# A change to a kernel

A Trainium2 kernel in raw Bass. Each change is traced through the code before it is run; then its result is given, and at the end why.

## The inputs

From the reference program:

~~~python
D_MODEL = 1024
BATCH = 1
SEQ = 256
DEPTH = 1
HEAD_DIM = 64
N_HEADS_MOBA = 8
N_HEADS_SB = 8
MOBA_WIDTH = N_HEADS_MOBA * HEAD_DIM
SB_WIDTH = N_HEADS_SB * HEAD_DIM
N_BRANCHES = 2
IN_WIDTH = 3 * MOBA_WIDTH + 3 * SB_WIDTH + N_BRANCHES * D_MODEL
MOBA_BLOCK = 256
MOBA_TOPK = 3
MOBA_Q_CHUNK = 16
SB_Q_BLOCK = 128
D_FF = 2816
CONV_WIDTH = 3
REL_BUCKETS = 32
REL_MAX_DIST = 128
NORM_EPS = 1e-6
NEG_INF = -1e30
DEPTH_2 = 2
GRID_W = 64
CTX_LEN = 256
EPS = 1e-6
A_WIDTH = D_MODEL // 2
A_CONV_W = 31
B_GROUPS = 4
B_WIDTH = D_MODEL // 2
B_GROUP_DIM = B_WIDTH // B_GROUPS
C_WIDTH = D_MODEL // 2
C_CONV_W = 3
N_Q_HEADS = (D_MODEL // 2) // HEAD_DIM
N_KV_HEADS = max(N_Q_HEADS // 4, 1)
Q_GROUP = N_Q_HEADS // N_KV_HEADS
ATT_WIDTH = N_Q_HEADS * HEAD_DIM
KV_WIDTH = N_KV_HEADS * HEAD_DIM
WINDOW = 128
BLOCK = 128
ROPE_BASE = 10000.0
NEG_INF_2 = -1e30
EVEN_IN = 3 * A_WIDTH + 2 * B_WIDTH
EVEN_MIX = A_WIDTH + B_WIDTH
ODD_MIX = C_WIDTH + ATT_WIDTH
def setup_inputs(seed=0):
    out = dict(first_inputs(seed))
    for name, value in second_inputs(seed + 1).items():
        if name != "x":
            out[name + "_2"] = value
    return out
def setup_inputs(seed=0):
    import zlib
    import numpy as np
    out = dict(_drawn_inputs(seed))
    spreads = {}
    factors = {'b_conv': 4.628,
     'ctx_2': 16.248,
     'c_ctx_2': 7.575,
     'e_norm_2': 8.0,
     'e_b_mod_2': 5.238,
     'e_a_conv_b_2': 8.0,
     'e_a_ln_g_2': 8.0,
     'e_a_ln_b_2': 8.0,
     'e_a_pw_b_2': 8.0,
     'o_norm_2': 7.673,
     'o_b_mod_2': 3.637,
     'o_sink_2': 8.0,
     'final_norm_2': 8.43}
    for name, (base, spread) in spreads.items():
        noise = np.random.default_rng([zlib.crc32(name.encode()), seed]).standard_normal(out[name].shape)
        drawn = base * np.exp(spread * noise) if base else spread * noise
        out[name] = __import__('jax').numpy.asarray(drawn.astype(out[name].dtype))
    for name, factor in factors.items():
        out[name] = (out[name] * factor).astype(out[name].dtype)
    return out
~~~

## The kernel

This version passes the check below. Parts that the changes do not touch are left out, as marked.

~~~python
import numpy as np
from contextlib import ExitStack
import concourse.bass as bass
from concourse import mybir
F32 = mybir.dt.float32
F32R = mybir.dt.float32r
BF16 = mybir.dt.bfloat16
ALU = mybir.AluOpType
ACT = mybir.ActivationFunctionType
AX_X = mybir.AxisListType.X
P = 128
T = 256
D = 1024
KT = D // P
HD = 64
NH = 8
FF_STEPS = 11
CHUNK = 2048
RAW = 4
SPL = 3
EPS = 1e-6
NEG = -1e30
BIG = 3.0e38
QK = 0.125
LIN_QKV, LIN_GATE, LIN_BR, LIN_OUT, LIN_FFN = 0, 12, 20, 24, 28
LIN_EIN = LIN_FFN + 3 * FF_STEPS
LIN_PW = LIN_EIN + 10
LIN_EOUT = LIN_PW + 1
LIN_OIN = LIN_EOUT + 4
LIN_OOUT = LIN_OIN + 13
N_LIN = LIN_OOUT + 4
OIN_CHUNK = {u: c for c, u in enumerate((0, 1, 2, 4, 5, 7, 8, 10, 12, 14))}
MOD_FIRST = 8
N_MOD = 48
LIN_OPEN = 1
ADA_SC_M, ADA_SH_M, ADA_GT_M, ADA_SH_F, ADA_SC_F, ADA_GT_F = 0, 4, 8, 12, 16, 20
E_SC, E_SH, E_GT, O_SC, O_SH, O_GT = 24, 28, 32, 36, 40, 44
CONV_W = 31
CONV_VECTOR = {2: [(0, 0, 13)], 3: [(0, 13, 25)], 4: [(0, 25, 31), (2, 0, 4)], 5: [(2, 4, 16)], 6: [(2, 16, 28)],
               7: [(2, 28, 31), (3, 0, 14)], 8: [(3, 14, 31)]}
CONV_SCALAR = {2: [(1, 0, 7)], 3: [(1, 7, 14)], 4: [(1, 14, 21)], 5: [(1, 21, 28)], 6: [(1, 28, 31), (3, 0, 6)],
               7: [(3, 6, 17)], 8: [(3, 17, 28)], 9: [(3, 28, 31)]}
PRODS = 3
def stream_order():
    order = [("lin", 0)] + [("mod", m) for m in range(MOD_FIRST)]
    m = MOD_FIRST
    for j in range(LIN_BR + 2):
# ... lines 48 to 66 left out
ORDER = stream_order()
RAW_OF_LIN = [0] * N_LIN
RAW_OF_MOD = [0] * N_MOD
for _r, (_kind, _n) in enumerate(ORDER):
    (RAW_OF_LIN if _kind == "lin" else RAW_OF_MOD)[_n] = _r
VEC_SIZES = [("mod_bias", 4 * N_MOD), ("g_mix", 8), ("g_ffn", 8), ("g_final", 8),
# ... lines 73 to 75 left out
VEC = {}
# ... lines 77 to 80 left out
N_VEC = _at
# ... lines 82 to 86 left out
def mod_col(m, t, v):
    return 4 * m + 2 * t + v
def build(nc, xs_d, cond_d, vec_d, rel_d, w_d, fw_d, c0_d, c1_d, c2_d, c3_d, diff_d, out_d):
    ctx = ExitStack()
    with ctx:
        def sb(name, shape, dt=F32):
            return ctx.enter_context(nc.sbuf_tensor(name, shape, dt))
        sems = {}
        def sem(name):
            if name not in sems:
                sems[name] = ctx.enter_context(nc.semaphore(name))
            return sems[name]
# ... lines 99 to 103 left out
        g_hi = sb("g_hi", [P, 2, T], F32R)
        g_lo = sb("g_lo", [P, 2, T], F32R)
# ... lines 106 to 115 left out
        arena = sb("arena", [P, 10496])
        att = sb("att", [P, 7 * 384])
        rstd = sb("rstd", [P, 2 * T])
        bank = [ctx.enter_context(nc.psum_tensor(f"bank{i}", [P, 512], F32)) for i in range(4)]
        wide = ctx.enter_context(nc.psum_tensor("wide", [P, 4, 512], F32))
# ... lines 121 to 128 left out
        TREV = 3
# ... lines 130 to 137 left out
        cv = arena[:, 3072:3584].rearrange("p (t n) -> p t n", n=T)
# ... lines 139 to 144 left out
        UW = T + 30
# ... lines 146 to 168 left out
        def col(name, i):
            return vec[:, bass.ds(VEC[name] + i, 1)]
        def modc(m, t, v=0):
            return modv[:, mod_col(m, t, v):mod_col(m, t, v) + 1]
        def shift_col(base, k, v=0):
            return modc(base + k // 2, k % 2, v)
        def conv_part(t, k, engine):
            acc, src = conv[:, t, :].rearrange("p (s n) -> p s n", s=2), u_pad[:, t, :, k:k + T]
            if t == 3:
                s = 0 if engine == "vector" else 1
                acc, src = acc[:, s, :], src[:, s, :]
            return acc, src
        def mod_row(base, v):
            return modv[:, 4 * base:4 * base + 16].rearrange("p (k v) -> p k v", v=2)[:, :, v]
        class Steps:
            def __init__(self, eng, name):
                self.eng, self.sem, self.base, self.off = eng, sem(name), 0, 0
            def mark(self, ins):
                self.base += 1
                ins.then_inc(self.sem, 1)
            def value(self):
                return self.off + self.base
            def wait(self):
                self.eng.wait_ge(self.sem, self.value())
            def enter(self, i, per):
                self.off, self.per, self.start = i * per, per, self.base
            def leave(self, count):
                assert self.base - self.start == self.per, (self.base, self.start, self.per)
                self.base = self.start + self.per * count
                self.off = 0
        NORMS = {"mix": (0, 0, 0, (ADA_SH_M, 0), 0), "even_ctx": (1, 1, 24, (E_SH, 1), 24),
# ... lines 200 to 202 left out
        def square_tmp(name):
            return gain_sq if name == "odd_ctx" else norm_tmp
        def squares_before(n):
            return KT * (n + (n > 3))
        block = ctx.enter_context(nc.Block())
        @block.sync
        def _(sp):
            def load(r, slot, freed=None):
                if freed is not None:
                    sp.wait_ge(sem("lo_done" if freed[0] == "lin" else "mod_done"), freed[1] + 1)
                src = w_d[bass.ds(r, 1), :, :].rearrange("a p n -> (a p) n")
                sp.dma_start(raw[:, slot, :], src).then_inc(sem(f"arrived{slot}"), 16)
# ... lines 215 to 232 left out
                sp.dma_start(out_d[:, 4 * half:4 * half + 4, :], xs[:, 4 * half:4 * half + 4, 0:T]).then_inc(sem("stored"), 16)
            sp.wait_ge(sem("stored"), 32)
        @block.gpsimd
        def _(pool):
            pool.memset(zeros[:, :], 0.0).then_inc(sem("zeros_set"), 1)
            for h in range(NH):
                pool.wait_ge(sem("sb_ln"), h + 1)
                pool.wait_ge(sem("sb_relu"), h + 1)
                nc.gpsimd.tensor_tensor(sb_r, sb_r, sb_t, ALU.add).then_inc(sem("sb_sum"), 1)
                pool.wait_ge(sem("sb_sum"), h + 1)
                nc.gpsimd.tensor_tensor(sb_r, sb_r, past, ALU.mult).then_inc(sem("sb_kept"), 1)
            def product(c):
                pool.wait_ge(sem("gelu_done"), c + 1)
                pool.wait_ge(sem("value_conv"), c + 1)
                nc.gpsimd.tensor_tensor(cv, cv, cg, ALU.mult).then_inc(sem("ffn_mult"), 1)
            product(0)
            with pool.Fori(0, FF_STEPS - 1) as i:
                product(i + 1)
            pool.wait_ge(sem("ffn_down_evac"), 8)
            pool.memset(u_pad[:, :, :, 0:15], 0.0).then_inc(sem("pads_set"), 1)
            pool.memset(u_pad[:, :, :, 15 + T:UW], 0.0).then_inc(sem("pads_set"), 1)
            n = 0
            for t in (1, 3):
                pool.wait_ge(sem("conv_opened"), 1 if t == 1 else 2)
                for k in range(1, CONV_W):
                    acc, _ = conv_part(t, k, "scalar")
                    pool.wait_ge(sem("prod_ready"), n + 1)
                    if n:
                        pool.wait_ge(sem("prod_used"), n)
                    prod = conv_prod[n % PRODS]
                    prod = prod.rearrange("p (s n) -> p s n", s=2) if t == 1 else prod[:, 0:T]
                    nc.gpsimd.tensor_tensor(acc, acc, prod, ALU.add).then_inc(sem("prod_used"), 1)
                    n += 1
            for g in range(4):
                pool.wait_ge(sem("y_b_raw"), g + 1)
                pool.wait_ge(sem("ein_evac"), 10)
                nc.gpsimd.tensor_tensor(y_b[:, g, :], y_b[:, g, :], sgate[:, 4 + g, :], ALU.mult).then_inc(sem("y_b"), 1)
        @block.scalar
        def _(act):
# ... lines 272 to 278 left out
            def split(j, slot=None, rslot=None, arrived=None):
                if isinstance(j, int):
                    if j >= N_LIN:
                        return
                    r = RAW_OF_LIN[j]
                    slot, rslot, arrived = j % SPL, r % RAW, 16 * (r // RAW + 1)
                act.wait_ge(sem(f"arrived{rslot}"), arrived)
                if not isinstance(j, int) or j >= SPL:
                    act.wait_ge(sem("lin_done"), LIN_OPEN + j - (SPL - 1))
                nc.scalar.copy(w_hi[:, slot, :], raw[:, rslot, :]).then_inc(sem("hi_done"), 1)
            preloads = []
            def preload(func):
                preloads.append(func)
                c = 39 + len(preloads)
                me.mark(nc.scalar.activation(small[:, c:c + 1], eps_col, func))
            def squares(name, ready):
                n, s = NORMS[name][:2]
                preload(ACT.Ln)
                for k in range(KT):
                    for sname, v in ready(k):
                        act.wait_ge(sem(sname), v)
                    nc.scalar.activation(square_tmp(name)[:, k, :], xs[:, k, s * T:(s + 1) * T],
                                         ACT.Square).then_inc(sem("squares"), 1)
            def rstd_of(name):
                n, s = NORMS[name][:2]
                act.wait_ge(sem("sumsq"), n + 1)
                out = rstd[:, s * T:(s + 1) * T]
                me.mark(nc.scalar.activation(out, bank[2 + s][:, s * T:(s + 1) * T], ACT.Ln, bias=EPS_AP, scale=1.0 / D))
                me.wait()
                nc.scalar.activation(out, out, ACT.Exp, scale=-0.5).then_inc(sem("rstd_ready"), 1)
            def shift_hi(name):
                n, s, _, (sh, v), before = NORMS[name]
                for k in range(KT):
                    act.wait_ge(sem("normed"), before + k + 1)
                    nc.scalar.activation(h_hi[:, k, s * T:(s + 1) * T], norm_tmp[:, k, :], ACT.Identity,
                                         bias=shift_col(sh, k, v), scale=1.0).then_inc(sem("norm_hi"), 1)
            eps_col = small[:, 63:64]
            eps2_col = small[:, 59:60]
            EPS_AP = eps_col
# ... lines 318 to 325 left out
            def load_trev(h):
                act.dma_start(trev[:, h % TREV, :], bass.AP(diff_d.tensor, 384 * h, [[1, P], [1, T]])
                              ).then_inc(sem(f"trev_loaded{h % TREV}"), 16)
# ... lines 329 to 336 left out
            with act.Fori(0, 2) as i:
                for n in range(6):
                    j = 6 * i + n
                    r_ahead = MOD_FIRST + 4 * ((n + 2) // 3) + (n + 2) % 3
                    split(j + 2, (n + 2) % SPL, r_ahead % RAW, 32 * i + 16 * (r_ahead // RAW + 1))
                    act.wait_ge(sem("lin_done"), LIN_OPEN + j + 1)
                    nc.scalar.copy(proj[:, bass.ds(j, 1), :].rearrange("p a n -> p (a n)"),
                                   bank[n % 2][:, :]).then_inc(sem("proj_evac"), 1)
# ... lines 345 to 390 left out
                    act.wait_ge(sem("lin_done"), LIN_OPEN + j + 1)
# ... lines 392 to 419 left out
            def conv_first(which, dst, c):
                for t in range(2):
                    tile = 2 * c + t + (22 if which else 0)
                    nc.scalar.activation(dst[:, t, :], bank[which][:, t * T:(t + 1) * T], ACT.Identity,
                                         bias=col("b_conv", tile), scale=col("w_conv", 88 + tile)).then_inc(sem("tap2"), 1)
            split(LIN_FFN + 2)
            act.wait_ge(sem("lin_done"), LIN_OPEN + LIN_FFN + 1)
            conv_first(0, cv, 0)
            split(LIN_FFN + 3)
            act.wait_ge(sem("lin_done"), LIN_OPEN + LIN_FFN + 2)
# ... lines 430 to 433 left out
            nc.scalar.copy(g_hi[:, :, :], cv).then_inc(sem("g_hi_done"), 1)
# ... lines 435 to 438 left out
                act.wait_ge(sem("lin_done"), LIN_OPEN + j + 1)
                act.wait_ge(sem("g_lo_done"), i + 1)
                conv_first(0, cv, i + 1)
                split(j + 3, (j0 + 3) % SPL, (r0 + 4) % RAW, 16 * i + 16 * ((r0 + 4) // RAW + 1))
                act.wait_ge(sem("lin_done"), LIN_OPEN + j + 2)
# ... lines 444 to 448 left out
                act.wait_ge(sem("lin_done"), LIN_OPEN + j + 3)
                nc.scalar.copy(g_hi[:, :, :], cv).then_inc(sem("g_hi_done"), 1)
# ... lines 451 to 470 left out
            def chunk_banks(i):
                b = 2 * (i % 2)
                return wide[:, b:b + 2, :]
            def fourier_evac(g):
                for s in range(2):
                    act.wait_ge(sem("four_a"), 2 * g + s + 1)
                    if g:
                        act.wait_ge(sem("four_b"), g)
                    nc.scalar.copy(four[s], bank[2 * s][:, :]).then_inc(sem("four_ready"), 1)
            def fourier_out(g):
                act.wait_ge(sem("four_b"), g + 1)
                nc.scalar.copy(y_b[:, g, :], bank[1][:, :]).then_inc(sem("y_b_raw"), 1)
            n_prod = 0
            for i in range(10):
                split(LIN_EIN + i + 2)
                for t, k0, k1 in CONV_SCALAR.get(i, ()):
                    act.wait_ge(sem("glu_done"), 1 if t == 1 else 2)
                    act.wait_ge(sem("pads_set"), 2)
                    for k in range(k0, k1):
# ... lines 490 to 500 left out
                        n_prod += 1
                act.wait_ge(sem("lin_done"), LIN_OPEN + LIN_EIN + i + 1)
                src = chunk_banks(i)
                if i < 4 and i % 2 == 0:
# ... lines 505 to 540 left out
            for t in range(4):
                act.wait_ge(sem("y_a"), t + 1)
                nc.scalar.copy(h_hi[:, 4 + t, :], ln_tmp[:, t, :]).then_inc(sem("y_hi"), 1)
            act.wait_ge(sem("lin_done"), LIN_OPEN + LIN_PW + 1)
            for t in range(4):
                act.wait_ge(sem("y_b"), t + 1)
# ... lines 547 to 557 left out
            for i in range(3):
                j = LIN_OIN + i
                split(j + 2)
                act.wait_ge(sem("lin_done"), LIN_OPEN + j + 1)
                if i < 2:
                    nc.scalar.copy(q_raw[:, 512 * i:512 * (i + 1)], wide[:, i, :]).then_inc(sem("q_raw"), 1)
# ... lines 564 to 567 left out
            def window_pt(u):
                act.wait_ge(sem("wt_done"), u + 1)
                if u >= 2:
                    act.wait_ge(sem("wpv_done"), u - 1)
                nc.scalar.copy(w_pt[u % 2], bank[2 + u % 2][:, :]).then_inc(sem("wpt_ready"), 1)
            for u in range(18):
# ... lines 574 to 582 left out
                                         accum_out=small[:, 32 + 2 * (u % 2):33 + 2 * (u % 2)]).then_inc(sem("wexp"), 1)
                    t, b = (u // 2) % 4, u // 8
                    nc.scalar.activation(small[:, 33 + 2 * (u % 2):34 + 2 * (u % 2)], nb, ACT.Exp, scale=1.0,
                                         bias=col("sink", t + 4 * b)).then_inc(sem("wexp"), 1)
                if c is not None:
                    act.wait_ge(sem("lin_done"), LIN_OPEN + LIN_OIN + 3 + c + 1)
                    src = wide[:, c % 2, :].rearrange("p (t n) -> p t n", n=T)
                    if c < 4 and c % 2 == 0:
                        nc.scalar.copy(ccx[:, c:c + 2, 1:1 + T], src).then_inc(sem("oin_evac"), 1)
                    elif c in (4, 5):
                        nc.scalar.copy(cb[:, 2 * c - 8:2 * c - 6, :], src).then_inc(sem("oin_evac"), 1)
                    elif c >= 6:
                        nc.scalar.copy(cg_ag[:, 2 * (c - 6):2 * (c - 6) + 2, :], src).then_inc(sem("oin_evac"), 1)
                if 1 <= u < 17:
                    window_pt(u - 1)
            for half in range(2):
                g = cg_ag[:, 4 * half:4 * half + 4, :]
                nc.scalar.activation(g, g, ACT.Silu).then_inc(sem("silu_gates"), 1)
            act.wait_ge(sem("y_c"), 1)
            nc.scalar.copy(h_hi[:, 0:4, 0:T], y_c).then_inc(sem("yo_hi"), 1)
            act.wait_ge(sem("y_d"), 1)
            nc.scalar.copy(h_hi[:, 4:8, 0:T], rot_tmp.rearrange("p (t n) -> p t n", n=T)).then_inc(sem("yo_hi"), 1)
            for i in range(4):
                split(LIN_OOUT + i + 2)
            squares("last", lambda k: [("oout_evac", k + 1)])
            rstd_of("last")
        @block.vector
        def _(dve):
            me = Steps(dve, "dve_steps")
            def mod(m, rslot, arrived, j, slot, both=None):
                if both is None:
# ... lines 614 to 618 left out
                if not isinstance(j, int) or j >= SPL:
                    dve.wait_ge(sem("lin_done"), LIN_OPEN + j - (SPL - 1))
                if not isinstance(m, int) or m:
                    dve.wait_ge(sem("mod_done"), m)
# ... lines 623 to 631 left out
            def mods_before(j):
                r, mods = RAW_OF_LIN[j] - 1, []
                while r > MOD_FIRST and ORDER[r][0] == "mod":
                    mods.insert(0, ORDER[r][1])
                    r -= 1
                return mods
            def mod_static(m, j):
                r = RAW_OF_MOD[m]
                mod(m, r % RAW, 16 * (r // RAW + 1), j, j % SPL)
            def split(j, slot=None, rslot=None, mod_before=None, done=0):
                if isinstance(j, int):
                    if j >= N_LIN:
                        return
                    slot, rslot = j % SPL, RAW_OF_LIN[j] % RAW
                if isinstance(j, int):
                    for mod_before in mods_before(j)[done:]:
                        mod_static(mod_before, j)
                    mod_before = (mods_before(j) or [None])[-1]
                if mod_before is not None:
                    dve.wait_ge(sem("mod_done"), mod_before + 1)
                dve.wait_ge(sem("hi_done"), j + 1)
                nc.vector.tensor_tensor(w_lo[:, slot, :], raw[:, rslot, :], w_hi[:, slot, :].bitcast(F32),
                                        ALU.subtract).then_inc(sem("lo_done"), 1)
            def coefficients(at, gain, scale_cols):
                nc.vector.scalar_tensor_tensor(coef[:, at:at + 8], scale_cols, 1.0, vec[:, VEC[gain]:VEC[gain] + 8],
                                               ALU.add, ALU.mult).then_inc(sem("coef_ready"), 1)
            batches = []
            def mod_bias(m0, m1):
                one = m0 < E_SC or m0 >= O_GT
                dve.wait_ge(sem("mod_done"), m1)
                a, b = 4 * m0, 4 * m1
                dst, bias = modv[:, a:b], vec[:, VEC["mod_bias"] + a:VEC["mod_bias"] + b]
                if one:
                    dst, bias = (z.rearrange("p (c v) -> p c v", v=2)[:, :, 0] for z in (dst, bias))
                nc.vector.tensor_tensor(dst, dst, bias, ALU.add).then_inc(sem("mod_biased"), 1)
                batches.append(m1)
                dve.wait_ge(sem("mod_biased"), len(batches))
            def norm(name, coefs_before, scale=None, rstd_of=None):
# ... lines 670 to 674 left out
                for k in range(KT + 2):
# ... lines 676 to 679 left out
                    if k >= 2:
                        dve.wait_ge(sem("norm_hi"), before + k - 1)
                        nc.vector.scalar_tensor_tensor(h_lo[:, k - 2, s * T:(s + 1) * T], norm_tmp[:, k - 2, :],
                                                       shift_col(sh, k - 2, v),
                                                       h_hi[:, k - 2, s * T:(s + 1) * T].bitcast(F32),
                                                       ALU.add, ALU.subtract).then_inc(sem("norm_lo"), 1)
            nc.vector.memset(rel[32:33, :], 1.0).then_inc(sem("rel_one"), 1)
            nc.vector.memset(small[:, 59:60], EPS * EPS).then_inc(sem("eps_set"), 1)
# ... lines 688 to 706 left out
            for h in range(NH + 1):
# ... lines 708 to 721 left out
                if h >= 3 and h % 2:
                    pair = (h - 3) // 2
                    dve.wait_ge(sem("att_hi"), pair + 1)
                    nc.vector.tensor_tensor(h_lo[:, pair::4, T:2 * T], wide[:, 3, :].rearrange("p (a n) -> p a n", a=2),
                                            h_hi[:, pair::4, T:2 * T].bitcast(F32), ALU.subtract).then_inc(sem("att_lo"), 1)
                if h == NH:
                    break
# ... lines 729 to 739 left out
            nc.vector.tensor_tensor(h_lo[:, 3::4, T:2 * T], wide[:, 3, :].rearrange("p (a n) -> p a n", a=2),
                                    h_hi[:, 3::4, T:2 * T].bitcast(F32), ALU.subtract).then_inc(sem("att_lo"), 1)
            mod_bias(8, 20)
            coefficients(8, "g_ffn", mod_row(ADA_SC_F, 0))
            for i in range(4):
                split(LIN_BR + i + 2)
                n, two = i // 2, i % 2
                dve.wait_ge(sem("lin_done"), LIN_OPEN + LIN_BR + i + 1)
                if i == 0:
                    dve.wait_ge(sem("gates_ready"), 1)
# ... lines 750 to 754 left out
                else:
# ... lines 756 to 761 left out
                    nc.vector.tensor_tensor(h_lo[:, 4 * n:4 * n + 4, 0:T], m.rearrange("p (k n) -> p k n", n=T),
                                            h_hi[:, 4 * n:4 * n + 4, 0:T].bitcast(F32),
                                            ALU.subtract).then_inc(sem("mixed_lo"), 1)
            for i in range(4):
                split(LIN_OUT + i + 2)
                dve.wait_ge(sem("lin_done"), LIN_OPEN + LIN_OUT + i + 1)
                for t in range(2):
                    k = 2 * i + t
                    nc.vector.scalar_tensor_tensor(xs[:, k, 0:T], bank[i % 2][:, t * T:(t + 1) * T], shift_col(ADA_GT_M, k),
                                                   xs[:, k, 0:T], ALU.mult, ALU.add).then_inc(sem("out_evac"), 1)
            norm("ffn", 2)
            def conv_taps(which, dst, c, first):
                dve.wait_ge(sem("tap2"), 4 * c + 2 * which + 2)
                for t in range(2):
                    tile = 2 * c + t + (22 if which else 0)
                    me.mark(nc.vector.scalar_tensor_tensor(dst[:, t, 1:T], bank[which][:, t * T:(t + 1) * T - 1],
                                                           col("w_conv", 44 + tile), dst[:, t, 1:T], ALU.mult, ALU.add))
                me.wait()
                for t in range(2):
                    tile = 2 * c + t + (22 if which else 0)
                    ins = nc.vector.scalar_tensor_tensor(dst[:, t, 2:T], bank[which][:, t * T:(t + 1) * T - 2],
                                                         col("w_conv", tile), dst[:, t, 2:T], ALU.mult, ALU.add)
                    if t == 0:
                        me.mark(ins)
                ins.then_inc(sem("gate_conv" if which else "value_conv"), 1)
            def product_lo(c):
                dve.wait_ge(sem("g_hi_done"), c + 1)
                nc.vector.tensor_tensor(g_lo[:, :, :], cv, g_hi[:, :, :].bitcast(F32), ALU.subtract).then_inc(sem("g_lo_done"), 1)
            split(LIN_FFN + 2)
            conv_taps(0, cv, 0, True)
            split(LIN_FFN + 3)
            conv_taps(1, cg, 0, True)
            product_lo(0)
            j0, r0 = LIN_FFN + 2, RAW_OF_LIN[LIN_FFN + 2]
            with dve.Fori(0, FF_STEPS - 1) as i:
                me.enter(i, 7)
                j = 3 * i + j0
                mod(i + E_SH + 1, (r0 + 2) % RAW, 16 * i + 16 * ((r0 + 2) // RAW + 1), j + 2, (j0 + 2) % SPL, True)
                split(j + 2, (j0 + 2) % SPL, (r0 + 3) % RAW, i + E_SH + 1)
                conv_taps(0, cv, i + 1, False)
                split(j + 3, (j0 + 3) % SPL, (r0 + 4) % RAW)
                conv_taps(1, cg, i + 1, False)
                split(j + 4, (j0 + 4) % SPL, (r0 + 5) % RAW)
                product_lo(i + 1)
            me.leave(FF_STEPS - 1)
            mod_bias(20, 24)
            mod_bias(24, 36)
            coefficients(16, "e_norm", mod_row(E_SC, 0))
            coefficients(24, "e_norm", mod_row(E_SC, 1))
            split(LIN_EIN + 1)
            dve.wait_ge(sem("coef_ready"), 3)
            nc.vector.tensor_tensor(coef[:, 16:24], coef[:, 16:24], vec[:, VEC["g_final"]:VEC["g_final"] + 8],
                                    ALU.mult).then_inc(sem("coef_ready"), 1)
            for k in range(KT):
                if k % 2 == 0:
                    if k < 6:
                        dve.wait_ge(sem("down_bank"), k // 2 + 1)
                    else:
                        dve.wait_ge(sem("lin_done"), LIN_OPEN + LIN_EIN)
                nc.vector.scalar_tensor_tensor(xs[:, k, 0:T], wide[:, k // 2, (k % 2) * T:(k % 2 + 1) * T],
                                               shift_col(ADA_GT_F, k), xs[:, k, 0:T], ALU.mult,
# ... lines 823 to 859 left out
            for t in range(6):
                if t < 4:
                    nc.vector.tensor_tensor(conv[:, t, :], conv[:, t, :], rstd[:, :], ALU.mult).then_inc(sem("ln_scaled"), 1)
                if t >= 2:
                    dve.wait_ge(sem("u_hi"), t - 1)
                    nc.vector.tensor_tensor(h_lo[:, t - 2, :], conv[:, t - 2, :], h_hi[:, t - 2, :].bitcast(F32),
                                            ALU.subtract).then_inc(sem("u_lo"), 1)
            for t in range(4):
                if t < 3:
                    dve.wait_ge(sem("pw_tile"), t + 1)
                else:
                    dve.wait_ge(sem("lin_done"), LIN_OPEN + LIN_PW + 1)
                nc.vector.scalar_tensor_tensor(ln_tmp[:, t, :], wide[:, t, :], col("pw_b", t), sgate[:, t, :],
                                               ALU.add, ALU.mult).then_inc(sem("y_a"), 1)
                dve.wait_ge(sem("y_hi"), t + 1)
                nc.vector.tensor_tensor(h_lo[:, 4 + t, :], ln_tmp[:, t, :], h_hi[:, 4 + t, :].bitcast(F32),
                                        ALU.subtract).then_inc(sem("y_lo"), 1)
            for t in range(4):
                dve.wait_ge(sem("y_hi"), 5 + t)
                nc.vector.tensor_tensor(h_lo[:, t, :], y_b[:, t, :], h_hi[:, t, :].bitcast(F32),
                                        ALU.subtract).then_inc(sem("y_lo"), 1)
            split(LIN_PW + 2)
            for i in range(4):
                split(LIN_EOUT + i + 2)
                dve.wait_ge(sem("lin_done"), LIN_OPEN + LIN_EOUT + i + 1)
                for t in range(2):
                    for s in range(2):
# ... lines 887 to 917 left out
            for u in range(16):
# ... lines 919 to 927 left out
                if c in (1, 3):
                    dve.wait_ge(sem("lin_done"), LIN_OPEN + LIN_OIN + 3 + c + 1)
                    dve.wait_ge(sem("oin_evac"), c // 2 + 1)
                    dst = ccx[:, c - 1:c + 1, 1:1 + T]
                    nc.vector.tensor_tensor(dst, dst, wide[:, 1, :].rearrange("p (t n) -> p t n", n=T),
                                            ALU.mult).then_inc(sem("ccx_done"), 1)
# ... lines 934 to 943 left out
                    dve.wait_ge(sem("ccx_done"), 2)
# ... lines 945 to 952 left out
                    dve.wait_ge(sem("oin_evac"), 4)
                    me.mark(nc.vector.tensor_tensor(y_c, y_c, cb, ALU.mult))
            dve.wait_ge(sem("silu_gates"), 1)
            me.wait()
            nc.vector.tensor_tensor(y_c, y_c, cg_ag[:, 0:4, :], ALU.mult).then_inc(sem("y_c"), 1)
            dve.wait_ge(sem("silu_gates"), 2)
# ... lines 959 to 968 left out
                dve.wait_ge(sem("lin_done"), LIN_OPEN + LIN_OOUT + i + 1)
# ... lines 970 to 978 left out
        def _(pe):
            mm = nc.tensor.matmul
            ident, ones = c0[:, 0:P], c0[:, P:2 * P]
            def triple(out, w, x, start, stop, skip=False):
                for n, (a, b) in enumerate(((0, 0), (0, 1), (1, 0))):
                    last = mm(out, w[a], x[b], start=start and n == 0, stop=stop and n == 2, skip_group_check=skip)
                return last
            def whl(slot, a, n):
                return w_hi[:, slot, a:a + n], w_lo[:, slot, a:a + n]
            def hhl(k, a, n):
                return h_hi[:, k, a:a + n], h_lo[:, k, a:a + n]
            def features(j, slot, outs, a, n, order=None, ready=None):
                pe.wait_ge(sem("lo_done"), j + 1)
                order = order or [(k, k) for k in range(KT)]
                for m in range(2):
                    for i, (k, hk) in enumerate(order):
                        if ready and m == 0:
                            ready(hk)
                        last = triple(outs[m], whl(slot, 256 * k + P * m, P), hhl(hk, a, n), i == 0, i == KT - 1)
                last.then_inc(sem("lin_done"), 1)
            def tokens(j, slot, outs, a):
                pe.wait_ge(sem("lo_done"), j + 1)
                for m in range(2):
                    for k in range(KT):
                        last = triple(outs[m], hhl(k, a + P * m, P), whl(slot, 256 * k, 256), k == 0, k == KT - 1)
                last.then_inc(sem("lin_done"), 1)
            def halves(b):
                return b[:, 0:T], b[:, T:2 * T]
            def sum_squares(name):
                n, s = NORMS[name][:2]
                if n and s == 0:
                    pe.wait_ge(sem("rstd_ready"), n)
                for k in range(KT):
                    pe.wait_ge(sem("squares"), squares_before(n) + k + 1)
                    last = mm(bank[2 + s][:, s * T:(s + 1) * T], ones, square_tmp(name)[:, k, :], start=(k == 0), stop=(k == KT - 1))
                    if n == 0 and k == 0:
                        last.then_inc(sem("lin_done"), LIN_OPEN)
                last.then_inc(sem("sumsq"), 1)
            def tile_ready(name):
                return lambda k: pe.wait_ge(sem("norm_lo"), NORMS[name][4] + k + 1)
            pe.wait_ge(sem("rel_loaded"), 32)
            pe.wait_ge(sem("rel_one"), 1)
# ... lines 1021 to 1023 left out
            def qkv_step(i, n):
                j = 6 * i + n
                if not isinstance(i, int) or j >= 2:
                    pe.wait_ge(sem("proj_evac"), j - 1)
                if n < 4:
                    features(j, n % SPL, halves(bank[n % 2]), 0, T, ready=tile_ready("mix") if j == 0 else None)
                else:
                    tokens(j, n % SPL, halves(bank[n % 2]), 0)
# ... lines 1032 to 1034 left out
            def q_of(h, branch, a, b):
                t, p0 = h // 2, HD * (h % 2)
                return proj[p0:p0 + HD, 6 * branch + t // 2, (t % 2) * T + a:(t % 2) * T + b]
            def k_of(h, branch, a, b):
                t, p0 = h // 2, HD * (h % 2)
                return proj[p0:p0 + HD, 6 * branch + 2 + t // 2, (t % 2) * T + a:(t % 2) * T + b]
            def v_of(h, branch, m):
                return proj[:, 6 * branch + 4 + h // 4, m * T + (h % 4) * HD:m * T + (h % 4 + 1) * HD]
            def weighted_values(h):
                pe.wait_ge(sem("pt_ready"), h + 1)
                pe.wait_ge(sem("aw_ready"), h + 1)
                if h >= 2 and h % 2 == 0:
                    pe.wait_ge(sem("att_lo"), h // 2)
                p0 = HD * (h % 2)
                for branch, w in ((0, pt[h % 2]), (1, aw)):
                    c = branch * T
                    mm(wide[p0:p0 + HD, 3, c:c + T], v_of(h, branch, 0), w[:, 0:T], start=True, stop=False)
                    last = mm(wide[p0:p0 + HD, 3, c + P:c + T], v_of(h, branch, 1), w[:, T:T + P], start=False, stop=True)
                last.then_inc(sem("pv_done"), 1)
            pe.wait_ge(sem("proj_evac"), 12)
            pe.wait_ge(sem("c1_loaded"), 16)
            def transposed_probs(h):
                pe.wait_ge(sem("prob_ready"), h + 1)
                if h:
                    pe.wait_ge(sem("pt_ready"), h)
                nc.tensor.transpose(wide[:, 1, 0:128], prob[:, 0:128], ident)
                nc.tensor.transpose(wide[:, 1, 128:256], prob[:, 128:256], ident)
                nc.tensor.transpose(wide[:, 1, 256:384], prob[:, 256:384], ident).then_inc(sem("pt_done"), 1)
            def stick_exponents(h):
                pe.wait_ge(sem("sb_kept"), h + 1)
                if h:
                    pe.wait_ge(sem("sb_min"), h)
                e = bank[2]
                mm(e[:, 0:256], k_of(h, 1, 0, 128), q_of(h, 1, 0, 256), start=True, stop=False)
                mm(e[:, 0:256], tri8, sb_r[:, 0:256], start=False, stop=False)
                mm(e[:, 128:256], all8, sb_r[:, 256:384], start=False, stop=True)
                mm(e[:, 256:384], k_of(h, 1, 128, 256), q_of(h, 1, 128, 256), start=True, stop=False)
                mm(e[:, 256:384], tri8, sb_r[:, 256:384], start=False, stop=True).then_inc(sem("e_done"), 1)
# ... lines 1073 to 1094 left out
                    weighted_values(h - 1)
            for i in range(4):
                j = LIN_BR + i
                pe.wait_ge(sem("lo_done"), j + 1)
                if i == 0:
                    pe.wait_ge(sem("att_lo"), 4)
                if i == 2:
                    sum_squares("even_ctx")
                if i >= 2:
                    pe.wait_ge(sem("br_evac"), i - 1)
                for m in range(4):
                    out = wide[:, 2 * (i % 2) + m // 2, (m % 2) * T:(m % 2 + 1) * T]
                    for k in range(4):
                        last = triple(out, whl(j % SPL, 512 * k + P * m, P), hhl(4 * (i % 2) + k, T, T), k == 0, k == 3)
                last.then_inc(sem("lin_done"), 1)
            pe.wait_ge(sem("mixed_lo"), 2)
            pe.wait_ge(sem("gate_evac"), 8)
            for i in range(4):
                j = LIN_OUT + i
                if i >= 2:
                    pe.wait_ge(sem("out_evac"), 2 * (i - 1))
                features(j, j % SPL, halves(bank[i % 2]), 0, T)
            sum_squares("ffn")
            pe.wait_ge(sem("zeros_set"), 1)
            for b in range(4):
                mm(wide[:, b, :], zeros[:, 0:P], zeros[:, :], start=True, stop=False, skip_group_check=True)
            def down(j, slot, c):
                pe.wait_ge(sem("lo_done"), j + 1)
                pe.wait_ge(sem("g_lo_done"), c + 1)
                for k in range(2):
                    for m in range(KT):
                        last = triple(wide[:, m // 2, (m % 2) * T:(m % 2 + 1) * T], whl(slot, 1024 * k + P * m, P),
                                      (g_hi[:, k, :], g_lo[:, k, :]), False, True, skip=True)
                last.then_inc(sem("lin_done"), 1)
            features(LIN_FFN, LIN_FFN % SPL, halves(bank[0]), 0, T, ready=tile_ready("ffn"))
            features(LIN_FFN + 1, (LIN_FFN + 1) % SPL, halves(bank[1]), 0, T)
            j0, r0 = LIN_FFN + 2, RAW_OF_LIN[LIN_FFN + 2]
# ... lines 1132 to 1138 left out
            j = LIN_EIN - 1
            pe.wait_ge(sem("lo_done"), j + 1)
            pe.wait_ge(sem("g_lo_done"), FF_STEPS)
            for m in range(KT):
                for k in range(2):
                    last = triple(wide[:, m // 2, (m % 2) * T:(m % 2 + 1) * T], whl(j % SPL, 1024 * k + P * m, P),
                                  (g_hi[:, k, :], g_lo[:, k, :]), False, True, skip=True)
                if m % 2:
                    last.then_inc(sem("down_bank" if m < KT - 1 else "lin_done"), 1)
            for k in range(KT):
                pe.wait_ge(sem("squares"), squares_before(3) + 2 * k + 2)
# ... lines 1150 to 1155 left out
            def fourier_a(g):
                if g:
                    pe.wait_ge(sem("four_ready"), 2 * g)
                else:
                    pe.wait_ge(sem("fold_ready"), 2)
                    pe.wait_ge(sem("ein_evac"), 6)
                for s in range(2):
                    for lt in range(2):
                        last = mm(bank[2 * s][:, lt * T:(lt + 1) * T], b_val[:, g, s * T + lt * P:s * T + (lt + 1) * P],
                                  fold[:, g, :, :].rearrange("p c n -> p (c n)"), start=True, stop=True)
                    last.then_inc(sem("four_a"), 1)
            def fourier_b(g):
                pe.wait_ge(sem("four_ready"), 2 * g + 2)
                if g:
                    pe.wait_ge(sem("y_b_raw"), g)
                for s in range(2):
                    for q, (part, table) in enumerate(((0, cos_l), (1, sin_l))):
                        for lt in range(2):
                            last = mm(bank[1][:, s * T:(s + 1) * T], four[s][:, lt * T + part * P:lt * T + (part + 1) * P],
                                      table[:, lt, :], start=(q == 0 and lt == 0), stop=(q == 1 and lt == 1))
                last.then_inc(sem("four_b"), 1)
            for i in range(10):
# ... lines 1178 to 1183 left out
                else:
                    pe.wait_ge(sem("lo_done"), j + 1)
                    for s, ready in enumerate((tile_ready("even_x"), tile_ready("even_ctx"))):
                        for m in range(2):
                            for k in range(KT):
                                if m == 0:
                                    ready(k)
                                last = triple(wide[:, m, s * T:(s + 1) * T], whl(j % SPL, 256 * k + P * m, P),
                                              hhl(k, s * T, T), k == 0, k == KT - 1)
                    last.then_inc(sem("lin_done"), 1)
                if i >= 7:
                    fourier_b(i - 7)
# ... lines 1196 to 1209 left out
            last.then_inc(sem("ln_sumsq"), 1)
            pe.wait_ge(sem("lo_done"), LIN_PW + 1)
            pe.wait_ge(sem("ein_evac"), 10)
            for m in range(4):
                for k in range(4):
                    if m == 0:
                        pe.wait_ge(sem("u_lo"), k + 1)
                    last = triple(wide[:, m, :], whl(LIN_PW % SPL, 512 * k + P * m, P), hhl(k, 0, 2 * T), k == 0, k == 3)
                last.then_inc(sem("pw_tile" if m < 3 else "lin_done"), 1)
            for i in range(4):
                j = LIN_EOUT + i
# ... lines 1221 to 1223 left out
                features(j, j % SPL, (wide[:, b, :], wide[:, b + 1, :]), 0, 2 * T, [(k, (k + 4) % KT) for k in range(KT)],
                         None if i else lambda hk: pe.wait_ge(sem("y_lo"), (hk + 4) % KT + 1))
            sum_squares("odd_x")
            sum_squares("odd_ctx")
# ... lines 1228 to 1230 left out
            j = LIN_OIN + 2
            pe.wait_ge(sem("lo_done"), j + 1)
            for s in range(2):
                for k in range(KT):
                    if s:
                        tile_ready("odd_ctx")(k)
                    triple(wide[:, 2, s * T:(s + 1) * T], whl(j % SPL, 256 * k, P), hhl(k, s * T, T), k == 0, k == KT - 1)
                for tt in range(2 * s, 2 * s + 2):
                    for k in range(KT):
                        last = triple(wide[:, 3, tt * P:(tt + 1) * P], hhl(k, tt * P, P), whl(j % SPL, 256 * k + P, P),
                                      k == 0, k == KT - 1)
            last.then_inc(sem("lin_done"), 1)
            pe.wait_ge(sem("q_raw"), 3)
            pe.wait_ge(sem("rstd_ready"), 6)
            pe.wait_ge(sem("c3_loaded"), 16)
            mm(bank[0][:, :], swap, q_raw[:, 0:512], start=True, stop=True)
            mm(bank[1][:, :], swap, q_raw[:, 512:1024], start=True, stop=True)
            mm(bank[2][:, 0:T], swap, k_raw, start=True, stop=True).then_inc(sem("rot_done"), 1)
            def odd_chunk(c):
                if c is None:
                    return
                if c >= 2:
                    n = c - 2
                    if n < 4 and n % 2:
                        pe.wait_ge(sem("ccx_done"), n // 2 + 1)
                    else:
                        pe.wait_ge(sem("oin_evac"), n // 2 + 1 if n < 4 else n - 1)
                j = LIN_OIN + 3 + c
                features(j, j % SPL, halves(wide[:, c % 2, :]), 0, T)
            odd_chunk(0)
            pe.wait_ge(sem("roped"), 2)
            pe.wait_ge(sem("kv_evac"), 2)
            def unit(u):
                return (u // 2) % 4, u // 8, u % 2
            for u in range(18):
                if u < 16:
                    t, b, qt = unit(u)
                    p0 = HD * b
                    if u >= 2:
                        pe.wait_ge(sem("wexp"), 2 * (u - 1) - 1)
                    keys = slice(P, 2 * P) if qt == 0 else slice(0, P)
                    mm(bank[u % 2][:, :], q_rot[p0:p0 + HD, t, qt * P:(qt + 1) * P], k_all[p0:p0 + HD, :],
                       start=True, stop=False)
                    mm(bank[u % 2][:, keys], ident, band[:, qt * P:(qt + 1) * P], start=False,
                       stop=True).then_inc(sem("ws_done"), 1)
                if u:
                    odd_chunk(OIN_CHUNK.get(u))
                if 1 <= u < 17:
                    v = u - 1
                    pe.wait_ge(sem("wprob_ready"), v + 1)
                    if v >= 2:
                        pe.wait_ge(sem("wpt_ready"), v - 1)
                    for k in range(4):
                        last = nc.tensor.transpose(bank[2 + v % 2][:, k * P:(k + 1) * P],
                                                   w_prob[v % 2][:, k * P:(k + 1) * P], ident)
                    last.then_inc(sem("wt_done"), 1)
                if u >= 2:
                    v = u - 2
                    t, b, qt = unit(v)
                    pe.wait_ge(sem("wpt_ready"), v + 1)
                    out = wide[HD * b:HD * (b + 1), 2 + t // 2, (t % 2) * T + qt * P:(t % 2) * T + (qt + 1) * P]
                    for k in range(4):
# ... lines 1293 to 1295 left out
            for i in range(4):
# ... lines 1297 to 1299 left out
                features(j, j % SPL, halves(bank[i % 2]), 0, T,
                         ready=None if i else lambda k: pe.wait_ge(sem("yo_lo"), k // 4 + 1))
            sum_squares("last")
def shape_constants():
# ... lines 1304 to 1343 left out
def k8(w):
    n = w.shape[1] // 256
    return list(w.reshape(8, P, n, 256).transpose(2, 1, 0, 3).reshape(n, P, CHUNK))
def transposed(w):
    n = w.shape[1] // 256
    return list(w.T.reshape(n, 2, P, 1024).transpose(0, 2, 1, 3).reshape(n, P, CHUNK))
def k4(w):
    n = w.shape[1] // 512
    return list(w.reshape(4, P, n, 512).transpose(2, 1, 0, 3).reshape(n, P, CHUNK))
def k2(w):
    n = w.shape[0] // 256
    return list(w.reshape(n, 2, P, 1024).transpose(0, 2, 1, 3).reshape(n, P, CHUNK))
def tiles(v):
    return v.reshape(-1, P).T
def rows(m):
    return np.concatenate([tiles(r) for r in m], 1)
def kernel(**inputs):
# ... lines 1361 to 1422 left out
    aps = [nc.dram_tensor("in_" + k, v.shape, F32, kind="ExternalInput").ap() for k, v in arrays.items()]
    diff = nc.dram_tensor("diff", (8, 384), F32).ap()
    out = nc.dram_tensor("out", (P, KT, T), F32, kind="ExternalOutput").ap()
# ... lines 1426 to 1429 left out
~~~

## The check

Each version is built for the chip and then run in the instruction-level simulator with its race detector on. The run must end, and the outputs must be finite and agree with the reference within bounds. A version can fail by a data race, a semaphore race, a deadlock, NaN or inf, wrong values, a read of memory that it has not written, or a refusal by the build. The simulator fills memory that was never written with NaN and refuses most reads of bytes that still belong to an earlier tile. The race detector takes semaphore waits and drains, with what follows from them, as order. Queue order serves between TensorE's matmuls and transposes, except in the row-tile case below; on another engine it does not order a compute instruction's write after an earlier compute instruction's read, whatever the distance. It also counts as data races, when nothing orders them, two engines on one PSUM bank and 32-partition quadrant, reads included; two matmuls from different row tiles of one tiling mode into one bank and quadrant; and two Pool instructions in which different Q7 cores both read or both write the same 16 partitions, the cores being counted from each operand's start partition. A wait on an engine's compute instruction covers its earlier compute instructions. Most reads of SBUF or PSUM bytes last written under another tensor's name are refused, padding included.

## Change 1, to the kernel above

~~~diff
--- before.py
+++ after.py
@@ -29,7 +29,8 @@
 LIN_OIN = LIN_EOUT + 4
 LIN_OOUT = LIN_OIN + 13
 N_LIN = LIN_OOUT + 4
-OIN_CHUNK = {u: c for c, u in enumerate((0, 1, 2, 4, 5, 7, 8, 10, 12, 14))}
+OIN_PARTS = {u: [(u, 0), (u, 1)] if u < 4 else [(4 + (u - 4) // 2, u % 2)] for u in range(16)}
+OIN_CHUNK = {u: parts[-1][0] for u, parts in OIN_PARTS.items() if parts[-1][1] == 1}
 MOD_FIRST = 8
 N_MOD = 48
 LIN_OPEN = 1
@@ -245,6 +246,8 @@
                 pool.wait_ge(sem("gelu_done"), c + 1)
                 pool.wait_ge(sem("value_conv"), c + 1)
                 nc.gpsimd.tensor_tensor(cv, cv, cg, ALU.mult).then_inc(sem("ffn_mult"), 1)
+                pool.wait_ge(sem("g_hi_done"), c + 1)
+                nc.gpsimd.tensor_tensor(g_lo[:, :, :], cv, g_hi[:, :, :].bitcast(F32), ALU.subtract).then_inc(sem("g_lo_done"), 1)
             product(0)
             with pool.Fori(0, FF_STEPS - 1) as i:
                 product(i + 1)
@@ -595,6 +598,7 @@
                         nc.scalar.copy(cg_ag[:, 2 * (c - 6):2 * (c - 6) + 2, :], src).then_inc(sem("oin_evac"), 1)
                 if 1 <= u < 17:
                     window_pt(u - 1)
+            act.wait_ge(sem("oin_evac"), 8)
             for half in range(2):
                 g = cg_ag[:, 4 * half:4 * half + 4, :]
                 nc.scalar.activation(g, g, ACT.Silu).then_inc(sem("silu_gates"), 1)
@@ -784,14 +788,10 @@
                     if t == 0:
                         me.mark(ins)
                 ins.then_inc(sem("gate_conv" if which else "value_conv"), 1)
-            def product_lo(c):
-                dve.wait_ge(sem("g_hi_done"), c + 1)
-                nc.vector.tensor_tensor(g_lo[:, :, :], cv, g_hi[:, :, :].bitcast(F32), ALU.subtract).then_inc(sem("g_lo_done"), 1)
             split(LIN_FFN + 2)
             conv_taps(0, cv, 0, True)
             split(LIN_FFN + 3)
             conv_taps(1, cg, 0, True)
-            product_lo(0)
             j0, r0 = LIN_FFN + 2, RAW_OF_LIN[LIN_FFN + 2]
             with dve.Fori(0, FF_STEPS - 1) as i:
                 me.enter(i, 7)
@@ -802,7 +802,6 @@
                 split(j + 3, (j0 + 3) % SPL, (r0 + 4) % RAW)
                 conv_taps(1, cg, i + 1, False)
                 split(j + 4, (j0 + 4) % SPL, (r0 + 5) % RAW)
-                product_lo(i + 1)
             me.leave(FF_STEPS - 1)
             mod_bias(20, 24)
             mod_bias(24, 36)
@@ -1107,13 +1106,13 @@
                     for k in range(4):
                         last = triple(out, whl(j % SPL, 512 * k + P * m, P), hhl(4 * (i % 2) + k, T, T), k == 0, k == 3)
                 last.then_inc(sem("lin_done"), 1)
-            pe.wait_ge(sem("mixed_lo"), 2)
             pe.wait_ge(sem("gate_evac"), 8)
             for i in range(4):
                 j = LIN_OUT + i
                 if i >= 2:
                     pe.wait_ge(sem("out_evac"), 2 * (i - 1))
-                features(j, j % SPL, halves(bank[i % 2]), 0, T)
+                features(j, j % SPL, halves(bank[i % 2]), 0, T,
+                         ready=None if i else lambda k: pe.wait_ge(sem("mixed_lo"), k // 4 + 1))
             sum_squares("ffn")
             pe.wait_ge(sem("zeros_set"), 1)
             for b in range(4):
@@ -1246,18 +1245,23 @@
             mm(bank[0][:, :], swap, q_raw[:, 0:512], start=True, stop=True)
             mm(bank[1][:, :], swap, q_raw[:, 512:1024], start=True, stop=True)
             mm(bank[2][:, 0:T], swap, k_raw, start=True, stop=True).then_inc(sem("rot_done"), 1)
-            def odd_chunk(c):
-                if c is None:
-                    return
-                if c >= 2:
+            def odd_part(c, m):
+                j = LIN_OIN + 3 + c
+                if m == 0:
+                    pe.wait_ge(sem("lo_done"), j + 1)
                     n = c - 2
-                    if n < 4 and n % 2:
-                        pe.wait_ge(sem("ccx_done"), n // 2 + 1)
-                    else:
-                        pe.wait_ge(sem("oin_evac"), n // 2 + 1 if n < 4 else n - 1)
-                j = LIN_OIN + 3 + c
-                features(j, j % SPL, halves(wide[:, c % 2, :]), 0, T)
-            odd_chunk(0)
+                    if n >= 0:
+                        if n < 4 and n % 2:
+                            pe.wait_ge(sem("ccx_done"), n // 2 + 1)
+                        else:
+                            pe.wait_ge(sem("oin_evac"), n // 2 + 1 if n < 4 else n - 1)
+                for k in range(KT):
+                    last = triple(wide[:, c % 2, m * T:(m + 1) * T], whl(j % SPL, 256 * k + P * m, P), hhl(k, 0, T),
+                                  k == 0, k == KT - 1)
+                if m:
+                    last.then_inc(sem("lin_done"), 1)
+            for c, m in OIN_PARTS[0]:
+                odd_part(c, m)
             pe.wait_ge(sem("roped"), 2)
             pe.wait_ge(sem("kv_evac"), 2)
             def unit(u):
@@ -1274,7 +1278,8 @@
                     mm(bank[u % 2][:, keys], ident, band[:, qt * P:(qt + 1) * P], start=False,
                        stop=True).then_inc(sem("ws_done"), 1)
                 if u:
-                    odd_chunk(OIN_CHUNK.get(u))
+                    for c, m in OIN_PARTS.get(u, ()):
+                        odd_part(c, m)
                 if 1 <= u < 17:
                     v = u - 1
                     pe.wait_ge(sem("wprob_ready"), v + 1)
~~~

### Trace

1. Hunks in order.
- `OIN_PARTS` gives the chunk halves run per unit. `OIN_CHUNK` now maps a unit to the chunk completed there.
- Pool `product` gains a wait on `g_hi_done` and a subtract that reads `cv`, `g_hi`, writes `g_lo` and increments `g_lo_done`.
- Scalar gains `wait_ge(oin_evac, 8)` before the Silu pair.
- Vector loses `product_lo`: its definition, the first call and the loop call.
- TensorE, `LIN_OUT`: the wait for `mixed_lo` 2 becomes a wait per k in the first linear.
- TensorE: `odd_chunk` becomes `odd_part(c, m)` on `wide[:, c % 2, half m]`; both call sites follow.

2. The maps by hand. u=0..3 give both halves of chunks 0..3. Then u=4 (4,0), u=5 (4,1), u=6 (5,0), u=7 (5,1), and so on to u=14 (9,0), u=15 (9,1). `OIN_CHUNK` is {0:0, 1:1, 2:2, 3:3, 5:4, 7:5, 9:6, 11:7, 13:8, 15:9}. The old units were 0,1,2,4,5,7,8,10,12,14. All ten chunks appear once, and the last, u=15, is inside both the scalar range of 18 and the vector range of 16.

3. Is the Pool subtract legal? `cv` is in `arena`, and `g_hi`, `g_lo` come from `sb`. All are SBUF and 128 partitions from 0, so Pool touches no PSUM, which the Trainium skill's PSUM page forbids it. Each Q7 core keeps its own 16 partitions. The F32R output and the bitcast input are the forms the vector instruction had; the Trainium skill names no rule that bars Pool from that dtype. A small doubt remains on the builder.

4. Does the subtract see the finished product and `g_hi`? Pool multiplies into `cv` and increments `ffn_mult`. Scalar's `nc.scalar.copy(g_hi[:, :, :], cv)` increments `g_hi_done`, and Pool waits for c+1. The scalar wait on `ffn_mult` is on left-out lines (430 to 433, 444 to 448). Those lines are not changed, and the copy already needed the product. With that wait, the multiply is complete before `g_hi_done`, so same-engine visibility is closed too.

5. Is `g_lo` overwritten while TensorE reads it? In iteration i, j = 3i + LIN_FFN + 2. Scalar waits for `LIN_OPEN + j + 3` before the `g_hi` copy. Linear j is the value, j+1 the gate, j+2 the down of chunk i. So `g_hi_done` i+2 follows the down of chunk i. For i=0, the write of chunk 1 follows down(0); for i=5, chunk 6 follows down(5); for i=9, chunk 10 follows down(9). The Pool wait on `g_hi_done` c+1 carries this order, so the removed vector position is not needed for it.

6. Is `cv` overwritten during the Pool read? `act.wait_ge(sem("g_lo_done"), i + 1)` precedes `conv_first(0, cv, i + 1)`. Vector's later taps wait on `tap2`, incremented by that same `conv_first`, so vector is ordered after Pool's subtract as well. Pool's next multiply waits on `value_conv`, which follows those taps. `cg` is written by scalar after the same `g_lo_done` wait. All three writers are covered.

7. Waits removed from vector. `product_lo` called no `me.mark`. The taps mark 3 each, 6 per trip, and the seventh belongs to left-out lines of `mod`, so `me.enter(i, 7)` is untouched. The next vector instructions wait on their own semaphores: `tap2`, `hi_done`, `mod_done`. After the last trip vector runs `mod_bias`, `coefficients` and `split(LIN_EIN + 1)`, whose writes are `modv`, `coef` and `w_lo`, not `cv`. Its `xs` update waits on `down_bank`, which TensorE increments after `wait_ge(g_lo_done, FF_STEPS)`. Pool's own `u_pad` memsets wait for `ffn_down_evac` 8, later still.

8. Can the FFN now cycle? Down(i) needs `g_lo_done` i+1. Pool gives it after `g_hi_done` i+1, which needs down(i-1) only. For i=0 no down is needed. The count is 1 + 10 = 11 = `FF_STEPS`. No cycle appears.

9. The `mixed_lo` wait. For `LIN_OUT` i=0, `features` calls `ready(hk)` while m is 0: k=0..3 wait for 1, k=4..7 for 2. Vector's first increment covers `h_lo[:, 0:4, 0:T]` and the second 4:8, each with its `h_hi` read before it. Half m=1 runs after k=7 has waited for 2. The newly early work writes `bank[0][:, 0:T]` only. Could an old reader of that bank still run? `gate_evac` 8 is still waited, and `att_lo` 4 was waited before the `LIN_BR` linears. Vector's remaining branch evacuation reads `wide`, which `LIN_OUT` does not write. Production of `mixed_lo` 2 needs the `LIN_BR` linears, already issued, so no deadlock follows.

10. `odd_part` bank reuse. The wait sits at m=0, before either half is written: c=2 `oin_evac` 1, c=3 `ccx_done` 1, c=4 `oin_evac` 2, c=5 `ccx_done` 2, c=6 `oin_evac` 3, c=7 4, c=8 5, c=9 6. Evacuation increments come from c=0,2,4,5,6,7,8,9, so the values name chunk c-2 each time. `lin_done` is incremented only at m=1, after both halves, so neither evacuation nor a weight-slot overwrite can start between them. The `start` in half 1 clears the bank's written bits, but half 0 is already a complete sum, and no other matmul between u and u+1 writes `wide` 0 or 1: the scores use `bank[u % 2]`, the transposes `bank[2 + v % 2]`, the values `wide` 2 and 3.

11. Do producers lag the new units? TensorE at u=3 waits for `ccx_done` 1, from vector's u=1. At u=4 it waits for `oin_evac` 2, from scalar's u=2. At u=6, `ccx_done` 2 comes from u=3; at u=8, `oin_evac` 3 from u=5; at u=10, 4 from u=7; at u=14, 6 from u=11. All are earlier units. The placement of splits in the unit loops is left out, as are vector's y_c taps; only the printed parts are judged. If the splits keep the two-ahead pattern, chunk 4 is split at u=2 and chunk 6 at u=5, before TensorE's u=4 and u=8.

12. Scalar `oin_evac` 8: increments are 2 + 2 + 4 = 8, the last at u=15, all earlier on scalar itself. It resolves and orders the Silu after the copies into `cg_ag`, now needed because the last copy comes one unit later.

13. `h_hi` is rewritten by scalar under `yo_hi` after `y_c`. Chunk 9 now reads `h_hi` at u=15, but scalar waited for its `lin_done` before evacuating it, so that overwrite stays ordered. Vector's `y_c` multiply waits on `silu_gates`, which follows the same wait.

14. Weighing: no fault was found. The riskiest new access is Pool's write of `g_lo` against TensorE's reads in the previous down; it is closed by scalar's `act.wait_ge(sem("lin_done"), LIN_OPEN + j + 3)` together with Pool's `g_hi_done` wait. Residual risk lies in left-out unit-loop lines. The forecast is that the version passes.

Verdict before the run: it passes the check (chance of passing: 87 in 100).

### Result

The version passed the check.

## Why change 1 passed

A near version failed with a data race:

~~~text
RaceCondition: Single-core race (core 0)
READ(arena) without proper synchronization with prior op WRITE(arena) which is Activation instruction #566, but this READ is only synchronized with Activation instructions through #565.
Prior Instruction I-1717 : ACT TensorCopy wait:S[lin_done]>=90 out=[dt.float32@arena_set+8256:[[10496, 128], [1, 512]]] in=[dt.float32@wide_set+512:[[2048, 128], [1, 512]]]  update:S[oin_evac]++1
Current Instruction I-1725 : ACT Activation out=[dt.float32@arena_set+7744:[[10496, 128], [1, 1024]]] in=[dt.float32@arena_set+7744:[[10496, 128], [1, 1024]], 0, 1, 0] func=ActivationFunctionType.Silu  update:S[silu_gates]++1
~~~

From that version to this one:

~~~diff
--- before.py
+++ after.py
@@ -599,4 +599,5 @@
                 if 1 <= u < 17:
                     window_pt(u - 1)
+            act.wait_ge(sem("oin_evac"), 8)
             for half in range(2):
                 g = cg_ag[:, 4 * half:4 * half + 4, :]
~~~

The easiest break was the handover from the last gate copy to the Silu on the scalar engine. With `OIN_PARTS`, chunk 9 completes at u=15 instead of u=14. In unit 15 the scalar engine issues its `wexp` activations first, then the copy of chunk 9 into `cg_ag[:, 6:8]`.

The near version's message names that pair. The `lin_done` value 90 is 1+76+3+9+1, so instruction #566 is the copy of c=9. It writes 512 elements at 8256, the upper half of the 1024 at 7744 that the second Silu reads and writes. The Silu was ordered only through #565.

The likely source of that order is `window_pt(15)`: its `wt_done` wait follows `wprob_ready`, which follows the unit-15 `wexp` through left-out vector lines. Those activations precede the copy. In the passing kernel before the change, the copy stood in unit 14, before unit 15's `wexp`, so the same chain covered it.

`act.wait_ge(sem("oin_evac"), 8)` closes the gap. Chunks 0, 2 and 4 to 9 give exactly eight increments, so the value needs the last copy. The deciding rule comes from the message and the check's terms: issue order alone does not order the pair, while a wait on an engine's compute instruction covers that instruction and the engine's earlier compute instructions.

On a chip. No chip run of this version is shown, and a pass in the simulator leaves that open.

The trace in hindsight. Step 12 decided it: it counted `oin_evac` as 2 + 2 + 4 = 8, placed the last copy at u=15, and said the wait is "now needed because the last copy comes one unit later". It did not trace the `wexp`, `wprob_ready`, `wt_done` chain that had covered unit 14.

Step 14 ranked Pool's write of `g_lo` as the riskiest access; the near version's run shows the Silu handover failing without its wait. Steps 4, 7 and 11 rested partly on left-out lines: the `ffn_mult` wait, the seventh mark and the placement of the splits. The pass settles these for the simulator, along with step 3's doubt about Pool taking the F32R subtract.

To carry over. When a change moves a copy to a later unit of an unrolled loop, check whether the semaphore chain that ordered its reader on the same engine starts at an instruction issued before the copy's new place; if so, the reader needs a wait that covers the copy (on the copy itself or on a later compute instruction of that engine) or an explicit drain.
